# A change to a kernel

A Trainium2 kernel in raw Bass. Each change is traced through the code before it is run; then its result is given, and at the end why.

## The inputs

From the reference program:

~~~python
D_MODEL = 1024
BATCH = 1
SEQ = 512
DEPTH = 1
N_HEADS = 8
HEAD_DIM = 64
ATT_WIDTH = N_HEADS * HEAD_DIM
PATTERNS = ((128, 1), (512, 4), (2048, 16))
SSM_GROUPS = 16
SSM_GROUP_CH = 16
SSM_WIDTH = SSM_GROUPS * SSM_GROUP_CH
SSM_STATE = 64
D_FF = 2048
CONV_W = 3
IN_WIDTH = 3 * ATT_WIDTH + SSM_WIDTH + 2 * D_MODEL
EPS = 1e-6
NEG_INF = -1e30
DEPTH_2 = 2
MIX_WIDTH = D_MODEL
ATTN_HEADS = 8
ATTN_HEAD_DIM = 64
ATTN_DIM = ATTN_HEADS * ATTN_HEAD_DIM
CONV_DIM = D_MODEL // 4
CONV_WIDTH = 3
POOL_WINDOWS = (2, 4, 8, 16)
N_POOL_GROUPS = len(POOL_WINDOWS)
POOL_DIM = D_MODEL // 4
POOL_GD = POOL_DIM // N_POOL_GROUPS
D_FF_2 = 2816
Q_BLOCK = 128
RMS_EPS = 1e-6
SPLIT_SIZES = (ATTN_DIM, ATTN_DIM, ATTN_DIM, CONV_DIM, CONV_DIM, CONV_DIM, POOL_DIM)
IN_PROJ_WIDTH = sum(SPLIT_SIZES)
SPLIT_POINTS = tuple(int(v) for v in np.cumsum(SPLIT_SIZES)[:-1])
_drawn_inputs = setup_inputs
def setup_inputs(seed=0):
    out = dict(first_inputs(seed))
    for name, value in second_inputs(seed + 1).items():
        if name != "x":
            out[name + "_2"] = value
    return out
def setup_inputs(seed=0):
    import zlib
    import numpy as np
    out = dict(_drawn_inputs(seed))
    spreads = {}
    factors = {'g_mix': 8.0,
     'b_gate': 8.0,
     'a_re': 64.0,
     'a_im': 60.408,
     'log_dt': 64.0,
     'b_re': 64.0,
     'b_im': 64.0,
     'c_re': 64.0,
     'c_im': 64.0,
     'b_glu': 8.0,
     'g_ffn': 6.137,
     'b_conv': 8.0}
    for name, (base, spread) in spreads.items():
        noise = np.random.default_rng([zlib.crc32(name.encode()), seed]).standard_normal(out[name].shape)
        drawn = base * np.exp(spread * noise) if base else spread * noise
        out[name] = __import__('jax').numpy.asarray(drawn.astype(out[name].dtype))
    for name, factor in factors.items():
        out[name] = (out[name] * factor).astype(out[name].dtype)
    return out
~~~

## The kernel

This version passes the check below. Parts that the changes do not touch are left out, as marked.

~~~python
from collections import namedtuple
from contextlib import ExitStack
import concourse.bass as bass
from concourse import mybir
F32 = mybir.dt.float32
F32R = mybir.dt.float32r
ALU = mybir.AluOpType
ACT = mybir.ActivationFunctionType
P = 128
T = 512
D = 1024
DC = D // P
EPS = 1e-6
HEADS, HD = 8, 64
HEAD_PAIRS = HEADS // 2
TB = T // P
ATT_SCALE = HD ** -0.5
LAYERS = 2
# ... lines 19 to 23 left out
HALF2 = 11
# ... lines 25 to 57 left out
NORMS = 3 * LAYERS + 1
# ... lines 59 to 74 left out
def program(nc, d):
    ctx = ExitStack()
    with ctx:
# ... lines 78 to 88 left out
        h_hi = sb("h_hi", [P, HALF2, T], F32R)
        h_lo = sb("h_lo", [P, HALF2 + 1, T], F32R)
# ... lines 91 to 118 left out
        f_sq, gf_sq, f_acc, cross, cross_acc, gf_acc = (slot(n) for n in range(6))
# ... lines 120 to 171 left out
        banks = [ctx.enter_context(nc.psum_tensor(n, [P, T], F32)) for n in
                 ("unit_bank0", "unit_bank1", "stat_bank", "score0", "score1", "mix0", "mix1", "out_bank")]
        unit_bank, stat_bank, score, mix, out_bank = banks[0:2], banks[2], banks[3:5], banks[5:7], banks[7]
        square_sum, gf_sum, cross_sum = out_bank[:, 0:TB], mix[0][:, 0:TB], mix[0][:, TB:2 * TB]
        root_u = mix[0][:, 3 * TB:4 * TB]
        f_run, gf_run, cross_run = score[0][:], score[1][:], mix[0][:]
        first_f_run, first_gf_run = mix[0][:], mix[1][:]
        z_bank = banks[3:7]
        halves = (slice(0, T // 2), slice(T // 2, T))
        half_bank, half_rows = (unit_bank[1], unit_bank[0]), (stat_bank, mix[0])
        sum_bank = (mix[1], *score, unit_bank[0])
        root_last = out_bank[:, TB:2 * TB]
# ... lines 184 to 189 stand in the diff
        cols_loaded, masks_loaded = sem("cols_loaded"), sem("masks_loaded")
        ada_loaded = [sem(f"ada_loaded{i}") for i in range(DC)]
        second_loaded = [sem(f"second_loaded{i}") for i in range(DC)]
        third_loaded = sem("third_loaded")
        x0_sums, x0_root, x0_inverse, x0_spread = (
# ... lines 195 to 212 left out
        unit_done = sem("unit_done")
        taken = [sem(f"taken{i}") for i in range(2)]
# ... lines 215 to 223 left out
        fsq_ready = sem("fsq_ready")
        fsq_added = sem("fsq_added")
# ... lines 226 to 259 left out
        vec_step, act_step = sem("vec_step"), sem("act_step")
# ... lines 261 to 267 left out
        def tab(name, a=0, b=None):
            at, n = TABS[name]
            return tabs[:, at + a:at + (n if b is None else b)]
# ... lines 271 to 276 left out
        def ffn2(l, s, half=0):
# ... lines 278 to 289 left out
        def _(sp_eng):
# ... lines 291 to 296 left out
            def load_pairs(p0, w, first, pairs):
                n = w.shape[2]
                with e.Fori(0, pairs) as i:
# ... lines 300 to 420 left out
            for c in (*POOL_SUMS, DC - 1):
                if c in POOL_SUMS:
                    e.wait_ge(x_summed, DC + POOL_SUMS.index(c) + 1)
                else:
                    e.wait_ge(x_ready, DC * (NORMS - 1) + 1)
# ... lines 426 to 428 left out
        def _(e):
# ... lines 430 to 480 left out
            e.sem_inc(turn_ready, 1)
# ... lines 482 to 538 left out
        def _(e):
            def unit(p, s, hi, lo, ks, bank=None, first=0, before=None, signal=True, free=1, begin=True, end=True):
                bank = unit_bank[s] if bank is None else bank
                if signal is True or signal == "first":
                    e.wait_ge(lo_ready, 2 * p + s + 1)
                    e.wait_ge(taken[s], p + free)
                for n, k in enumerate(ks):
                    if before:
                        before(n)
                    wh = w_hi[:, s, (first + n) * P:(first + n + 1) * P]
                    wl = w_lo[:, s, (first + n) * P:(first + n + 1) * P]
                    last = n == len(ks) - 1
                    e.matmul(bank[:], wh, hi(k), start=begin and n == 0, stop=False)
                    e.matmul(bank[:], wh, lo(k), start=False, stop=False)
                    mm = e.matmul(bank[:], wl, hi(k), start=False, stop=end and last)
                if signal is True or signal == "last":
                    mm.then_inc(unit_done, 1)
# ... lines 556 to 559 left out
            def from_h(k):
                return h_hi[:, k, :]
            def from_h_lo(k):
                return h_lo[:, k, :]
            EIGHT = range(DC)
            def in_unit(p, s, free=1):
                unit(p, s, from_u, from_u_lo, EIGHT, free=free)
# ... lines 567 to 573 left out
            def group_rest(s, c, last=False):
                mm = e.matmul(group_bank[s][:], group_weights(s)[0][:, c * P:(c + 1) * P], u_lo[:, c, :], start=False,
                              stop=last)
                if last:
                    mm.then_inc(unit_done, 1)
            def group_low(s, c, last=False):
                mm = e.matmul(group_bank[s][:], group_weights(s)[1][:, c * P:(c + 1) * P], u_hi[:, c, :], start=False,
                              stop=last)
                if last:
                    mm.then_inc(unit_done, 1)
            def keep_warm(n, bank=score[0]):
                for _ in range(n):
                    e.matmul(bank[:, 0:P], tab("ident"), tab("ident"), start=True, stop=True)
            def token_sums(sums, src, first=True, last=True, blocks=range(TB)):
                for b in blocks:
                    mm = e.matmul(sums[:, b:b + 1], src[:, b * P:(b + 1) * P], tab("ones", 0, 1),
                                  start=first and b == 0, stop=last and b == TB - 1)
# ... lines 591 to 596 left out
            def spread(n, inv, bank):
                e.wait_ge(inverse_ready, n)
                for b in range(TB):
                    mm = e.matmul(bank[:, b * P:(b + 1) * P], inv[:, b:b + 1].broadcast_to([P, P]), tab("ident"),
                                  start=True, stop=True)
                mm.then_inc(spread_ready, 1)
            def third_high(p, c):
# ... lines 604 to 606 left out
                for w in (w_hi, w_lo):
                    e.matmul(unit_bank[0][:], w[:, 0, c * P:(c + 1) * P], u_hi[:, c, :],
                             start=c == 0 and w is w_hi, stop=False)
            def third_rest(p, early):
                for c in range(early):
                    e.matmul(unit_bank[0][:], w_hi[:, 0, c * P:(c + 1) * P], u_lo[:, c, :], start=False, stop=False)
                unit(p, 0, from_u, from_u_lo, range(early, DC), first=early, signal="last", begin=False)
            def first_units(q, inserts={}):
# ... lines 615 to 625 left out
                for c in EIGHT:
                    e.wait_ge(uhi_ready, DC * (1 + q) + c + 1)
                    for w in (first_hi, first_lo):
                        for s in range(2):
                            e.matmul(score[s][:], w[:, s, c * P:(c + 1) * P], u_hi[:, c, :],
                                     start=c == 0 and w is first_hi, stop=False)
# ... lines 632 to 636 left out
            def last_unit(r, p, n_k):
                def half_products(hf, inserts):
                    bank, cs = half_bank[hf], halves[hf]
# ... lines 640 to 644 left out
                    for k in range(n_k):
# ... lines 646 to 648 left out
                        e.matmul(bank[:, cs], wh, h_hi[:, k, cs], start=k == 0, stop=False)
                        e.matmul(bank[:, cs], wh, h_lo[:, k, cs], start=False, stop=False)
                        mm = e.matmul(bank[:, cs], wl, h_hi[:, k, cs], start=False, stop=k == n_k - 1)
# ... lines 652 to 657 left out
                def sums_of_rest(hf):
                    e.wait_ge(fsq_added, (DC - 1) * (r + 1))
                    sums(hf, f_acc, True)
                def sums_of_last(hf):
                    e.wait_ge(half_squared, hf + 1)
                    sums(hf, gf_sq, False).then_inc(half_summed, 1)
# ... lines 664 to 686 left out
            def first_norm():
# ... lines 688 to 691 left out
                first_units(FIRST_OF_NORM, {3: sums, 4: lambda: spread(1, inv_f, stat_bank),
                                            6: lambda: spread(2, inv_u, mix[1])})
            def norm(r, p):
                e.wait_ge(fsq_added, (DC - 1) * (r + 1))
                token_sums(square_sum, f_acc, last=False)
                keep_warm(3)
                e.wait_ge(fsq_ready, 2 * DC * r + 2 * (DC - 1) + 1)
                token_sums(square_sum, f_sq, first=False).then_inc(sums_ready, 1)
# ... lines 700 to 703 left out
                if r:
                    mm = token_sums(cross_sum, cross_acc)
                mm.then_inc(cross_sums, 1)
                keep_warm(4)
                first_units(FIRST_OF_NORM + r, {0: lambda: third_high(p, 0), 1: lambda: third_high(p, 1),
                                                6: lambda: spread(2 * r + 2, inv_u, out_bank)})
# ... lines 710 to 719 stand in the diff
                for i in range(TB):
                    mm = e.transpose(out_bank[:, i * P:(i + 1) * P], vT_st[:, i * P:(i + 1) * P], tab("ident"))
                mm.then_inc(done, 1)
            def mixer2(l):
                pm = mix2(l)
# ... lines 725 to 734 left out
                def head_pair(j):
# ... lines 736 to 757 left out
                    unit(pm + 2 * j + 1, 1, from_u, from_u_lo, range(DC // 2), signal="first", end=False)
# ... lines 759 to 761 left out
                    unit(pm + 2 * j + 1, 1, from_u, from_u_lo, range(DC // 2, DC), first=DC // 2, signal="last", begin=False)
# ... lines 763 to 782 left out
                with e.Fori(0, DC // 2) as i:
                    unit(pm + MIX2_IN + i, 0, from_h, from_h_lo, EIGHT,
                         before=cat_chunk)
                    unit(pm + MIX2_IN + i, 1, from_h, from_h_lo, EIGHT)
# ... lines 787 to 793 left out
            def turn_ada(m, bank, blocks):
                e.wait_ge(row_ready, m + 1)
                for b in range(blocks):
                    mm = e.transpose(bank[:, b * P:(b + 1) * P], ada_row[m][:, b * P:(b + 1) * P], tab("ident"))
                mm.then_inc(mod_turned, 1)
            def sum_rows(bank):
                e.wait_ge(ada_added, 6 * DC)
                for q in range(4):
                    mm = e.matmul(bank[32 * q:32 * q + 32, :], tab("ones", 0, 32), shift_sum[:, q * T:(q + 1) * T],
                                  start=True, stop=True)
                mm.then_inc(ada_used, 1)
            def reduce_ada(bank, added, src, n):
                e.wait_ge(ada_added, added)
                for c in range(n):
                    mm = e.matmul(bank[:, c:c + 1], src[:, c * P:(c + 1) * P], tab("ones", 0, 1), start=True,
# ... lines 809 to 811 left out
            for _ in range(8):
                e.matmul(mix[1][:], cols[:, 0:P], cols[:, 0:T], start=True, stop=True)
# ... lines 814 to 833 left out
            def both(product, c, ready=None, last=False):
                if ready is not None:
                    e.wait_ge(ready, c + 1)
                for s in range(2):
                    product(s, c, last) if last else product(s, c)
# ... lines 839 to 876 left out
            def inputs():
                e.wait_ge(B_ready, 4)
                e.wait_ge(us_chunked, 16 * 4 * STRIDE)
                for n, bank in enumerate((*score, *mix)):
                    for m in range(4):
                        i = 4 * (n % 2) + m
                        mm = e.matmul(bank[:, m * P:(m + 1) * P], B_turn[:, n // 2, i, :], us_chunk[:, i, :],
                                      start=True, stop=True)
                    mm.then_inc(bu_done, 1)
            def within_stride(n):
# ... lines 887 to 889 left out
                for m in range(4):
                    for part in range(2):
                        mm = e.matmul(stat_bank[0:32, m * P:(m + 1) * P], B_grown[:, part, 4 * n + m, 0, :],
                                      C_grown[:, part, 4 * n + m, 0:STRIDE, :].rearrange("p m c -> p (m c)"),
                                      start=part == 0, stop=part == 1)
                mm.then_inc(k_done, 1)
            def outputs(n):
# ... lines 897 to 900 left out
                for m in range(4):
                    i, at = 4 * n + m, m * P
                    e.matmul(stat_bank[:, at:at + P], within[:, i, :], us_chunk[:, i, :], start=True, stop=False)
                    for part in range(2):
                        mm = e.matmul(stat_bank[:, at + 1:at + P],
                                      C_grown[:, part, i, 1:STRIDE + 1, :].rearrange("p m c -> p (m c)"),
                                      states[:, part, i, 0:CHUNKS - 1], start=False, stop=part == 1)
# ... lines 908 to 918 left out
            def turn_probs(j, n):
# ... lines 920 to 923 left out
                for i in range(b + 1):
                    mm = e.transpose(mix[h][:, i * P:(i + 1) * P], nsc[:, h, i * P:(i + 1) * P], tab("ident"))
# ... lines 926 to 978 left out
            for c in EIGHT:
                p, s = MERGE1 + c // 2, c % 2
                unit(p, s, lambda k: h_hi[:, 5 + k, :], lambda k: h_lo[:, 4 + k, :], range(2),
                     bank=score[s], signal="first")
                unit(p, s, lambda k: h_hi[:, 7 + k, :], lambda k: h_lo[:, k, :], range(4), first=2,
                     signal="last")
            for c in EIGHT:
                unit(OUT1 + c // 2, c % 2, from_u, from_u_lo, EIGHT,
# ... lines 987 to 991 left out
            token_sums(square_sum, x_acc, last=False)
# ... lines 993 to 1001 left out
            for half in range(2):
                p0 = FFN1 + half * FFN1_HALF
                if half == 0:
                    unit(p0 + 1, 0, from_u, from_u_lo, EIGHT)
                    in_unit(p0 + 1, 1)
                with e.Fori(2 - 2 * half, HALF1) as i:
# ... lines 1008 to 1011 left out
                down(p0 + HALF1, HALF1 * half, HALF1)
            first_norm()
            for l in range(LAYERS):
                for s_ffn in range(2):
                    k_norm = 2 * s_ffn
                    for half in range(2):
                        p0 = ffn2(l, s_ffn, half)
                        if half == 0:
                            if l == 0 and s_ffn == 0:
                                unit(p0 + 1, 0, from_u, from_u_lo, EIGHT)
                            in_unit(p0 + 1, 1)
                        with e.Fori(2 - 2 * half, HALF2) as i:
                            in_unit(p0 + i, 0)
# ... lines 1025 to 1031 stand in the diff
                        last_unit(r, p, HALF2)
                    else:
                        norm(r, (ffn2(l + 1, 0) if s_ffn else mix2(l)) + 1)
                    if s_ffn == 0:
                        mixer2(l)
        @block.scalar
        def _(e):
# ... lines 1039 to 1041 left out
            def refill(p, s, n=D):
                if not isinstance(p, int) or p > 0:
                    e.wait_ge(unit_done, 2 * p + s - 1)
# ... lines 1045 to 1047 left out
            def square(q, c):
                if c >= 2:
                    e.wait_ge(sq_used, DC * q + c - 1)
                e.activation(sq[:, c % 2, :], x[:, c, :], ACT.Square).then_inc(sq_ready, 1)
            def token_root(out, src):
                e.activation(out, src, ACT.Sqrt, bias=eps[:], scale=1.0 / D).then_inc(root_ready, 1)
            def f_squares(p, s, part, c, g):
                e.wait_ge(taken[s], p + 2)
                settled()
                fc = part[:, bass.ds(c, 1), :].rearrange("p a t -> p (a t)")
                e.activation(f_sq, fc, ACT.Square).then_inc(fsq_ready, 1)
                if g is not None:
                    e.activation(gf_sq, fc, ACT.Square, scale=g(c)).then_inc(fsq_ready, 1)
# ... lines 1061 to 1063 left out
            def norm(r, p, part, g):
                ahead = r < NORMS - 1
                g = g if ahead else None
                def pair(i):
                    for s in range(2):
                        refill(p + i + 1, s, D if r in (2, 5) or r == 0 else RING)
                        f_squares(p + i, s, part, 2 * i + s, g)
                with e.Fori(0, DC // 2 - 2) as i:
# ... lines 1072 to 1079 left out
                f_squares(p, 0, part, DC - 2, g)
                if not ahead:
                    for hf, cs in enumerate(halves):
                        e.wait_ge(half_taken, hf + 1)
                        e.activation(gf_sq[:, cs], part[:, DC - 1, cs], ACT.Square).then_inc(half_squared, 1)
                        at = slice(2 * hf, 2 * hf + 2)
                        e.wait_ge(half_summed, hf + 1)
                        e.activation(root_last[:, at], square_sum[:, at], ACT.Sqrt, bias=eps[:],
                                     scale=1.0 / D).then_inc(half_root, 1)
# ... lines 1089 to 1091 left out
                        e.dma_start(d["out"][c][:, halves[1]], x[:, c, halves[1]]).then_inc(out_stored, 16)
                    for n, c in enumerate(PE_SUMS):
                        e.wait_ge(x_joined, n + 1)
                        e.activation(x[:, c, halves[1]], sum_bank[n][:, halves[1]], ACT.Copy).then_inc(x_copied, 1)
                        if n:
# ... lines 1097 to 1103 stand in the diff
                    e.wait_ge(x_ready, DC * r + c + 1)
                    gain = col("norm_g", 2 * r * DC + c)
                    e.activation(u_hi[:, c, :], x[:, c, :], ACT.Identity, scale=gain).then_inc(uhi_ready, 1)
                    if c == 0:
                        e.wait_ge(cross_sums, r + 1)
                        n = 2 * TB if r else TB
                        e.activation(totals[:, 0:n], mix[0][:, 0:n], ACT.Copy).then_inc(totals_ready, 1)
                    if c < DC - 2:
                        e.activation(u_all[:, c, :], x[:, c, :], ACT.Identity, scale=gain).then_inc(u_full, 1)
# ... lines 1113 to 1118 left out
            def first_norm(p):
                def high(p, s, c):
# ... lines 1121 to 1124 left out
                    e.activation(uc, xc, ACT.Identity, scale=final_gain[:, bass.ds(c, 1)]).then_inc(uhi_ready, 1)
                def squares(p, s, c):
                    high(p, s, c)
                    xc = x[:, bass.ds(c, 1), :].rearrange("p a t -> p (a t)")
                    e.activation(f_sq, xc, ACT.Square).then_inc(fsq_ready, 1)
                    e.activation(gf_sq, xc, ACT.Square, scale=col("g_final", c)).then_inc(fsq_ready, 1)
# ... lines 1131 to 1134 left out
                with e.Fori(0, DC // 2 - 2) as i:
# ... lines 1136 to 1151 left out
                e.activation(rstd[:], mix[1][:], ACT.Copy).then_inc(rstd_ready, 1)
# ... lines 1153 to 1168 left out
            for c in range(DC):
                e.activation(x_sq[:, c, :], x[:, c, :], ACT.Square).then_inc(x_squared, 1)
# ... lines 1171 to 1174 left out
            e.activation(root_x, score[1][:, 0:TB], ACT.Sqrt, bias=eps[:], scale=1.0 / D).then_inc(x0_root, 1)
# ... lines 1176 to 1188 left out
            for s in range(2):
                e.wait_ge(unit_done, s + 1)
                e.activation(us[:, s, :].rearrange("p (s k) -> p s k", s=STRIDE),
                             unit_bank[s].rearrange("p (k s) -> p s k", s=STRIDE), ACT.Copy).then_inc(taken[s], 1)
            def stage_q(bank):
                e.activation(q_st, bank[:], ACT.Copy, scale=-ATT_SCALE).then_inc(taken[0], 1)
            refill(in_pair(0, 1), 0)
            stage_q(group_bank[2])
            for n, bank in enumerate((score[0], *mix, out_bank)):
                e.wait_ge(B_turned, n + 1)
                e.activation(slot(12 + n), bank[:], ACT.Copy).then_inc(B_ready, 1)
            def gate(s, g):
                settled()
                e.activation(gates[:, bass.ds(g, 1), :].rearrange("p a t -> p (a t)"), unit_bank[s][:],
# ... lines 1203 to 1206 left out
            def heads(j):
                def exps(n):
                    b, h = divmod(n, 2)
                    W = (b + 1) * P
                    e.wait_ge(s_biased, 8 * j + n + 1)
                    e.activation(nsc[:, h, 0:W], nsc[:, h, 0:W], ACT.Exp, bias=stat[:, n:n + 1],
                                 scale=-1.0).then_inc(p_ready, 1)
                def divide(n):
                    b, h = divmod(n, 2)
                    W = (b + 1) * P
                    e.wait_ge(p_weighted, 8 * j + n + 1)
                    e.activation(nsc[:, h, 0:W], nsc[:, h, 0:W], ACT.Identity,
                                 scale=stat[:, 16 + n:17 + n]).then_inc(p_scaled, 1)
                last = j == HEAD_PAIRS - 1
                refill(in_pair(j, 1), 1)
                e.activation(k_st, unit_bank[1][:], ACT.Copy).then_inc(taken[1], 1)
                refill(in_pair(j, 2), 0)
                e.activation(vT_st, unit_bank[0][:], ACT.Copy).then_inc(taken[0], 1)
                if j:
                    take_out(j - 1)
                else:
                    for n, bank in enumerate((*score, *mix)):
                        e.wait_ge(bu_done, n + 1)
                        e.activation(f[:, n, :], bank[:], ACT.Copy).then_inc(bu_ready, 1)
                for n, (p, s) in enumerate(((2, 1), (3, 0), (3, 1), (4, 0))):
                    refill(in_pair(j, p), s)
                    if n < 3 or last:
                        gate(s if n < 3 else 0, 3 * j + n)
                    else:
                        e.wait_ge(s_done, 8 * j + 8)
                        stage_q(unit_bank[0])
# ... lines 1238 to 1241 left out
                    if last and n in (1, 2):
# ... lines 1243 to 1283 left out
            def squares_along(q, p0, refills):
# ... lines 1285 to 1294 left out
                for hf, cs in enumerate(halves):
# ... lines 1296 to 1299 left out
                    e.activation(sq[:, (DC - 1) % 2, cs], x[:, DC - 1, cs], ACT.Square).then_inc(x_half_squared, 1)
# ... lines 1301 to 1304 left out
            e.activation(root_f, square_sum, ACT.Sqrt, bias=eps[:], scale=1.0 / D).then_inc(x1_root, 1)
# ... lines 1306 to 1314 left out
            for half in range(2):
                p0 = FFN1 + half * FFN1_HALF
                def hidden1(i, first=False):
# ... lines 1318 to 1322 left out
                    else:
                        e.wait_ge(unit_done, 2 * (p0 + i) + 1)
# ... lines 1325 to 1346 left out
            for l in range(LAYERS):
                for s_ffn in range(2):
                    e.preload_act_table_set("silu_and_others")
                    r = 3 * l + 2 * s_ffn + 1
                    for half in range(2):
                        p0 = ffn2(l, s_ffn, half)
                        h0 = 16 + 44 * l + 22 * s_ffn + HALF2 * half
                        def hidden(i, n, ahead=True):
# ... lines 1355 to 1362 left out
                            e.wait_ge(hidden_ready, h0 - 16 + i + 1)
# ... lines 1364 to 1389 left out
                    for j in range(HEAD_PAIRS):
                        J = HEAD_PAIRS * l + j
                        def size(h, n):
                            b = WIDEST_FIRST[n]
                            W = (b + 1) * P
                            e.wait_ge(z_done, 8 * J + TB * h + n + 1)
                            e.activation(softp[:, b, 0:W], z_bank[b][:, 0:W], ACT.Abs).then_inc(act_step, 1)
                        def shrunk(h, n, step):
# ... lines 1398 to 1400 left out
                            e.activation(az, az, ACT.Exp, scale=-1.0).then_inc(act_step, 1)
# ... lines 1402 to 1441 left out
                    for m in range(2):
                        e.wait_ge(pool_done, 2 * l + m + 1)
                        settled()
                        e.activation(h_hi[:, 6 + m, :], score[m][:], ACT.Identity,
                                     scale=col("pool_scale", 2 * l + m)).then_inc(phi_ready, 1)
# ... lines 1447 to 1450 left out
        def _(e):
# ... lines 1452 to 1455 left out
            def passed():
                e.sem_inc(vec_passed, 1)
            def flat(ap):
                return ap.rearrange("p a t -> p (a t)")
            for free in (*taken, o_taken, o2_taken):
                e.sem_inc(free, 1)
# ... lines 1462 to 1468 left out
            e.sem_inc(prep_ready, 1)
# ... lines 1470 to 1556 left out
            def add_ada(k, loaded, added, src, halves, total):
# ... lines 1558 to 1560 left out
                for q, bank in enumerate(halves):
                    w = src[:, q * T:(q + 1) * T]
                    out = total[:, q * T:(q + 1) * T] if k == DC - 1 else bank[:]
                    if k:
                        e.scalar_tensor_tensor(out, w, c_act[:, k:k + 1], bank[:], ALU.mult, ALU.add).then_inc(ada_added, 1)
# ... lines 1566 to 1578 left out
            def take_half(half):
# ... lines 1580 to 1587 left out
                e.sem_inc(mod_ready, 1)
# ... lines 1589 to 1607 left out
            e.sem_inc(B_padded, 1)
# ... lines 1609 to 1671 left out
            def heads(j):
                def score_bias(n):
                    b, h = divmod(n, 2)
                    W = (b + 1) * P
# ... lines 1676 to 1679 left out
                def weigh(n):
                    b, h = divmod(n, 2)
                    W = (b + 1) * P
# ... lines 1683 to 1686 left out
                def take_probs(n):
# ... lines 1688 to 1691 left out
                    e.tensor_copy(pT(h, b).rearrange("p i t -> p (i t)"), mix[h][:, 0:(b + 1) * P]).then_inc(
# ... lines 1693 to 1702 left out
                for n in range(0, 2 * TB, 2):
# ... lines 1704 to 1715 left out
                    if n >= 4 and j == 0:
                        grow(C_grown, STRIDE + 1, per_state("c_re"), per_state("c_im"), True, (n // 2 - 2,), (4, 6))
                        if n == 6:
                            e.sem_inc(C_ready, 1)
# ... lines 1720 to 1751 left out
            for i in range(DC // 2):
                for s in range(2):
# ... lines 1754 to 1757 left out
                    e.wait_ge(unit_done, 2 * p + s + 1)
                    step(e.tensor_tensor(stat_bank[:], score[s][:], g_ssm, ALU.mult))
                    e.tensor_tensor(slot(25), unit_bank[s][:], g_att, ALU.mult).then_inc(taken[s], 1)
                    e.wait_ge(taken[s], p + 2)
                    e.tensor_tensor(out_bank[:], stat_bank[:], slot(25), ALU.add).then_inc(merged_ready, 1)
                    add_ada(c, 32, 0, ada_gate[:, c % 4, :], mix, gate_sum)
# ... lines 1764 to 1767 left out
            def take_update(p, s, c, gate):
                xc = flat(x[:, bass.ds(c, 1), :])
                e.wait_ge(unit_done, 2 * p + s + 1)
                e.scalar_tensor_tensor(xc, unit_bank[s][:], mod[:, bass.ds(gate + c, 1)], xc, ALU.mult,
                                       ALU.add).then_inc(taken[s], 1)
            def last_update(p, gate):
                c = DC - 1
                e.wait_ge(unit_done, 2 * p + 2)
                for cs, done in zip(halves, (x_half_taken, taken[1])):
                    e.scalar_tensor_tensor(x[:, c, cs], unit_bank[1][:, cs], mod[:, gate + c:gate + c + 1], x[:, c, cs],
                                           ALU.mult, ALU.add).then_inc(done, 1)
            step(e.memset(stat_bank[:], 0.0))
            for k in range(DC):
                add_ada(k, 64, 2 * DC, ada_shift[k % 3], (*score, *mix), shift_sum)
                if k:
# ... lines 1783 to 1785 left out
                    e.sem_inc(sq_used, 1)
# ... lines 1787 to 1789 left out
            def gated_update(p0, gate):
                with e.Fori(0, DC // 2) as i:
# ... lines 1792 to 1797 left out
            e.sem_inc(mod_ready, 1)
# ... lines 1799 to 1809 left out
            e.sem_inc(prep_ready, 1)
            for half in range(2):
                p0 = FFN1 + half * FFN1_HALF
                def hidden1(i, first=False):
# ... lines 1814 to 1829 left out
                    else:
                        e.wait_ge(unit_done, 2 * (p0 + i) + 2)
                        e.tensor_tensor(ffn_h, unit_bank[1][:], ffn_s, ALU.mult).then_inc(taken[1], 1)
# ... lines 1833 to 1837 left out
                if half == 0:
                    for i in range(1, HALF1):
                        for k in range(2 * i - 2, 2 * i if i <= DC // 2 else 2 * i - 2):
                            add_ada(k, 80, 6 * DC, ada_gate[:, k % 4, :], mix, gate2_sum)
# ... lines 1842 to 1844 left out
                else:
                    with e.Fori(0, HALF1) as i:
# ... lines 1847 to 1849 left out
            def last_halves(g):
# ... lines 1851 to 1859 left out
                def scale(hf, c, out, done):
# ... lines 1861 to 1866 left out
                for c in range(DC):
# ... lines 1868 to 1871 left out
                    scale(0, c, f[:, c, halves[0]], f_scaled)
                e.wait_ge(half_spread, 2)
                for c in range(DC - 1):
                    scale(1, c, f[:, c, halves[1]], f_scaled if c in POOL_SUMS else t_ready)
                c, cs = DC - 1, halves[1]
                step(e.scalar_tensor_tensor(unit_bank[1][:, cs], f[:, c, cs], g(c), half_rows[1][:, cs], ALU.mult,
                                            ALU.mult))
                e.tensor_tensor(x[:, c, cs], unit_bank[1][:, cs], x[:, c, cs], ALU.add).then_inc(x_ready, 1)
            def norm(r, p, take, part, g, update):
                ahead, crossed = r < NORMS - 1, 0 < r < NORMS - 1
                e.wait_ge(unit_done, 2 * p + 1)
# ... lines 1883 to 1885 left out
                if crossed:
                    e.memset(cross_run, 0.0)
# ... lines 1888 to 1890 left out
                def add_gf(c, out):
                    e.wait_ge(fsq_ready, 2 * (DC * r + c) + 2)
                    step(e.tensor_tensor(out, gf_run, gf_sq, ALU.add))
                def cross_of(c, fc):
                    settled()
                    step(e.scalar_tensor_tensor(cross, row(x, c), g(c), fc, ALU.mult, ALU.mult))
# ... lines 1897 to 1904 stand in the diff
                    if crossed and not direct:
# ... lines 1906 to 1914 stand in the diff
                        add_gf(c, gf_run)
                    e.sem_inc(fsq_added, 1)
                with e.Fori(0, DC // 2 - 1) as i:
                    turn = step.enter(i, 2 * ((2 if crossed else 0) + 1 + ahead))
                    for s in range(2):
                        chunk(p + i, s, 2 * i + s)
                step.at = turn + (DC // 2 - 1) * 2 * ((2 if crossed else 0) + 1 + ahead)
                p = p + DC // 2 - 1
                chunk(p, 0, DC - 2, 2)
                if not ahead:
                    last_halves(g)
                    return
# ... lines 1927 to 1932 stand in the diff
                for c in range(DC):
                    update(c)
                    if c == 5:
                        e.wait_ge(root_ready, 2 * r + 2)
                        e.reciprocal(inv_u, root_u).then_inc(inverse_ready, 1)
# ... lines 1938 to 1942 left out
            def take_x(p, s, c):
                xc = flat(x[:, bass.ds(c, 1), :])
                e.scalar_tensor_tensor(xc, unit_bank[s][:], mod[:, bass.ds(40 + c, 1)], xc, ALU.mult,
                                       ALU.add).then_inc(taken[s], 1)
            def take_f(p, s, c):
                fc = flat(f[:, bass.ds(c, 1), :])
                e.tensor_tensor(fc, unit_bank[s][:], fc, ALU.add).then_inc(taken[s], 1)
            def take_new(p, s, c):
                settled()
                e.tensor_copy(flat(f[:, bass.ds(c, 1), :]), unit_bank[s][:]).then_inc(taken[s], 1)
            def first_norm(p):
                e.wait_ge(unit_done, 2 * p + 1)
# ... lines 1955 to 1957 left out
                def chunk(p, s, c, own=True, final=False):
                    e.wait_ge(unit_done, 2 * p + s + 1)
# ... lines 1960 to 1965 left out
                    e.wait_ge(fsq_ready, 2 * c + 1)
                    step(e.tensor_tensor(f_acc if final else first_f_run, first_f_run, f_sq, ALU.add))
                    e.wait_ge(fsq_ready, 2 * c + 2)
                    step(e.tensor_tensor(gf_acc if final else first_gf_run, first_gf_run, gf_sq, ALU.add))
                    e.sem_inc(cross_ready if final else fsq_added, 1)
                with e.Fori(0, DC // 2 - 1) as i:
# ... lines 1972 to 1992 left out
            def post_norm(g):
                def update(c):
                    step(e.scalar_tensor_tensor(scaled_bank[c % 2][:], f[:, c, :], g(c), stat_bank[:], ALU.mult,
                                                ALU.mult))
                    e.tensor_tensor(x[:, c, :], scaled_bank[c % 2][:], x[:, c, :], ALU.add).then_inc(x_ready, 1)
# ... lines 1998 to 2008 stand in the diff
                        p0 = ffn2(l, s_ffn, half)
                        h0 = 16 + 44 * l + 22 * s_ffn + HALF2 * half
                        def hidden(i, first=False):
                            p, banks = p0 + i, score if first else unit_bank
                            done, at = (first_done, 2 * (FIRST_OF_NORM + r - 1)) if first else (unit_done, 2 * p)
# ... lines 2014 to 2019 left out
                            e.wait_ge(silu_ready, h0 + i + 1)
# ... lines 2021 to 2025 left out
                            e.wait_ge(hhi_ready, h0 + i + 1)
                            e.tensor_tensor(flat(h_lo[:, bass.ds(i, 1), :]), ffn_h,
                                            as32(flat(h_hi[:, bass.ds(i, 1), :])), ALU.subtract).then_inc(h_ready, 1)
                        if half == 0:
                            hidden(0, True)
# ... lines 2031 to 2037 stand in the diff
                    pm, r = mix2(l), 3 * l + 2
                    A, B = padded[:, 0, :], padded[:, 1, :]
                    Z = 16
                    lower, upper = slice(0, 64), slice(64, P)
# ... lines 2042 to 2063 left out
                    def take(p, s, out):
                        e.wait_ge(unit_done, 2 * p + s + 1)
                        e.tensor_tensor(out, unit_bank[s][:], rstd[:], ALU.mult).then_inc(taken[s], 1)
                    def take_q(j):
                        p = pm + 2 * j
                        e.wait_ge(unit_done, 2 * p + 1)
                        e.scalar_tensor_tensor(q_st, unit_bank[0][:], ATT_SCALE, rstd[:], ALU.mult,
# ... lines 2071 to 2074 left out
                    def head_pair(j):
                        J = HEAD_PAIRS * l + j
                        last = j == HEAD_PAIRS - 1
# ... lines 2078 to 2083 left out
                        def sum_kept(h, n):
# ... lines 2085 to 2087 left out
                            down = kept[:, b, 0:W][:, ::-1]
                            e.tensor_tensor_scan(down, carry[:, T - W:T][:, ::-1], down, 1e30, ALU.mult,
# ... lines 2090 to 2111 left out
                        def take_k():
                            take(pm + 2 * j + 2, 1, f[:, HEAD_PAIRS + 1, :] if last else k_st)
# ... lines 2114 to 2116 left out
                        take(pm + 2 * j + 1, 1, f[:, j, :])
# ... lines 2118 to 2121 left out
                        if last:
                            take(pm + 2 * j + 2, 0, f[:, HEAD_PAIRS, :])
# ... lines 2124 to 2127 left out
                        if last:
                            convolve(0)
                        take(pm + 2 * j + 3, 0, f[:, HEAD_PAIRS + 2, :] if last else vT_st)
                        if last:
# ... lines 2132 to 2139 left out
                    take(pm + 1, 0, vT_st)
# ... lines 2141 to 2146 left out
                    take(pm + 2 * HEAD_PAIRS + 1, 1, f[:, HEAD_PAIRS + 3, :])
# ... lines 2148 to 2159 left out
                    norm(r, pm + MIX2_IN, take_new, f, post_gain(r), post_norm(post_gain(r)))
# ... lines 2161 to 2245 left out
~~~

## The check

Each version is built for the chip and then run in the instruction-level simulator with its race detector on. The run must end, and the outputs must be finite and agree with the reference within bounds. A version can fail by a data race, a semaphore race, a deadlock, NaN or inf, wrong values, a read of memory that it has not written, or a refusal by the build. The simulator fills memory that was never written with NaN and refuses most reads of bytes that still belong to an earlier tile. The race detector takes semaphore waits and drains, with what follows from them, as order. Queue order serves between TensorE's matmuls and transposes, except in the row-tile case below; on another engine it does not order a compute instruction's write after an earlier compute instruction's read, whatever the distance. It also counts as data races, when nothing orders them, two engines on one PSUM bank and 32-partition quadrant, reads included; two matmuls from different row tiles of one tiling mode into one bank and quadrant; and two Pool instructions in which different Q7 cores both read or both write the same 16 partitions, the cores being counted from each operand's start partition. A wait on an engine's compute instruction covers its earlier compute instructions. Most reads of SBUF or PSUM bytes last written under another tensor's name are refused, padding included.

## Change 1, to the kernel above

~~~diff
--- before.py
+++ after.py
@@ -184,6 +184,9 @@
         carry = stat_bank
         x_ux = mix
         group_bank = (*unit_bank, score[1])
+        joined_bank = mix[1]
+        def last_bank(r):
+            return unit_bank[1] if r % 3 == 2 else joined_bank
         scaled_bank = (mix[1], unit_bank[1])
         consts_loaded = sem("consts_loaded")
         x_loaded = sem("x_loaded")
@@ -710,10 +713,15 @@
                 third_rest(p, THIRD_EARLY)
             def h_chunk(h0):
                 return lambda c: e.wait_ge(h_ready, h0 + c + 1)
-            def down(p0, h0, n_k, pairs=DC // 2):
-                with e.Fori(0, pairs) as i:
+            def down(p0, h0, n_k, pairs=DC // 2, joined=None):
+                looped = pairs if joined is None else pairs - 1
+                with e.Fori(0, looped) as i:
                     unit(p0 + i, 0, from_h, from_h_lo, range(n_k), before=h_chunk(h0))
                     unit(p0 + i, 1, from_h, from_h_lo, range(n_k))
+                if joined is not None:
+                    p = p0 + looped
+                    unit(p, 0, from_h, from_h_lo, range(n_k))
+                    unit(p, 1, from_h, from_h_lo, range(n_k), bank=joined_bank, begin=joined == 0, end=joined == 1)
             def turn_v(free, free_at, src_sem, src_at, done):
                 e.wait_ge(free, free_at)
                 e.wait_ge(src_sem, src_at)
@@ -1025,7 +1033,8 @@
                             in_unit(p0 + i, 1)
                         r = 3 * l + k_norm + 1
                         last = r == NORMS - 1 and half == 1
-                        down(p0 + HALF2, 16 + 44 * l + 22 * s_ffn + HALF2 * half, HALF2, DC // 2 - last)
+                        down(p0 + HALF2, 16 + 44 * l + 22 * s_ffn + HALF2 * half, HALF2, DC // 2 - last,
+                             half if r < NORMS - 1 else None)
                     if last:
                         p = p0 + HALF2 + DC // 2 - 1
                         unit(p, 0, from_h, from_h_lo, range(HALF2))
@@ -1097,7 +1106,11 @@
                             store(n - 1)
                     store(len(PE_SUMS) - 1)
                     return
-                f_squares(p, 1, part, DC - 1, g)
+                e.wait_ge(unit_done, 2 * p + 2)
+                e.wait_ge(fsq_added, (DC - 1) * (r + 1))
+                e.activation(f_sq, last_bank(r)[:], ACT.Square).then_inc(fsq_ready, 1)
+                e.wait_ge(taken[1], p + 2)
+                e.activation(gf_sq, part[:, DC - 1, :], ACT.Square, scale=g(DC - 1)).then_inc(fsq_ready, 1)
                 e.wait_ge(sums_ready, r + 1)
                 token_root(root_f, square_sum)
                 for c in range(DC):
@@ -1897,8 +1910,15 @@
                 def add_cross(out):
                     step(e.tensor_tensor(out, cross_run, cross, ALU.add))
                 def chunk(p, s, c, ahead_of_last=0):
+                    if ahead_of_last == 1:
+                        e.wait_ge(fsq_ready, 2 * (DC * r + c) + 1)
+                        e.tensor_copy(f[:, c, :], last_bank(r)[:]).then_inc(taken[s], 1)
+                        if crossed:
+                            e.wait_ge(taken[s], p + 2)
+                            cross_of(c, f[:, c, :])
+                        return
                     e.wait_ge(unit_done, 2 * p + s + 1)
-                    direct = crossed and take is take_new and ahead_of_last != 1
+                    direct = crossed and take is take_new
                     if direct:
                         cross_of(c, unit_bank[s][:])
                     take(p, s, c)
@@ -1906,9 +1926,7 @@
                         e.wait_ge(taken[s], p + 2)
                         cross_of(c, row(f, c))
                     if crossed:
-                        add_cross(cross_acc if ahead_of_last == 1 else cross_run)
-                    if ahead_of_last == 1:
-                        return
+                        add_cross(cross_run)
                     e.wait_ge(fsq_ready, 2 * DC * r + (2 if ahead else 1) * c + 1)
                     step(e.tensor_tensor(f_acc if ahead_of_last == 2 else f_run, f_run, f_sq, ALU.add))
                     if ahead:
@@ -1927,6 +1945,8 @@
                 chunk(p, 1, DC - 1, 1)
                 e.wait_ge(root_ready, 2 * r + 1)
                 e.reciprocal(inv_f, root_f).then_inc(inverse_ready, 1)
+                if crossed:
+                    add_cross(cross_acc)
                 add_gf(DC - 1, gf_acc)
                 e.sem_inc(cross_ready, 1)
                 e.wait_ge(spread_ready, 2 * r + 1)
@@ -1998,11 +2018,17 @@
                 return update
             first_norm(p0 + HALF1)
             for l in range(LAYERS):
-                def f_out(p0):
-                    with e.Fori(0, DC // 2) as i:
+                def f_out(p0, joined):
+                    with e.Fori(0, DC // 2 - joined) as i:
                         for s in range(2):
                             e.wait_ge(unit_done, 2 * (p0 + i) + s + 1)
                             take_new(p0 + i, s, 2 * i + s)
+                    if joined:
+                        p = p0 + DC // 2 - 1
+                        e.wait_ge(unit_done, 2 * p + 1)
+                        take_new(p, 0, DC - 2)
+                        e.wait_ge(unit_done, 2 * p + 2)
+                        e.sem_inc(taken[1], 1)
                 for s_ffn in range(2):
                     r = 3 * l + 2 * s_ffn + 1
                     for half in range(2):
@@ -2031,7 +2057,7 @@
                         with e.Fori(1 - half, HALF2) as i:
                             hidden(i)
                         if half == 0:
-                            f_out(p0 + HALF2)
+                            f_out(p0 + HALF2, r < NORMS - 1)
                     norm(r, p0 + HALF2, take_f, f, post_gain(r), post_norm(post_gain(r)))
                     if s_ffn:
                         continue
~~~

### Trace

1. The hunks, in order.
- H1: adds `joined_bank = mix[1]` and `last_bank(r)`, giving `unit_bank[1]` for r = 2, 5 and `mix[1]` otherwise.
- H2: TensorE `down` peels pair 3 when `joined` is given; unit s = 1 goes to `joined_bank`, `begin=joined == 0`, `end=joined == 1`.
- H3: passes `half` for r = 1, 3, 4 and `None` for r = 6 (`NORMS - 1` = 6).
- H4: ScalarE squares chunk 7 from `last_bank(r)` into `f_sq`, then from `part` into `gf_sq`; semaphores `unit_done`, `fsq_added`, `taken[1]`, `fsq_ready`.
- H5, H6: VectorE chunk 7 becomes a copy `last_bank(r)` to `f[:, 7, :]` plus `cross_of`; its `add_cross` leaves.
- H7: `add_cross(cross_acc)` follows the reciprocal.
- H8, H9: `f_out` with `joined` skips the copy of chunk 7 and does `sem_inc(taken[1], 1)`.

2. Unit counts. With `pairs` = 4 and `joined` set, `looped` = 3, so the loop covers p0..p0+2 and the tail covers p0+3: eight increments of `unit_done`, as before. For r = 6, half 0 runs 4 pairs, half 1 runs 3, and `f_out(..., False)` loops 4 times; both sides agree. The peeled s = 0 unit lacks `before=h_chunk(h0)`, but trip i = 0 already waited `h_ready` up to h0 + 11 on the same queue. For FFN1, `down` keeps `joined=None`.

3. Accumulation in `mix[1]`. Half 0: `start` on the first of 33 matmuls, no stop. Half 1: no start, stop on the last. The Trainium skill ("PSUM — Partial Sum Buffer") states that only TensorE changes the written-bits and that a starting matmul clears them over its own bank. Does a starting matmul hit `mix[1]` in between? Half 1 runs `in_unit` and `down` into `unit_bank`; `keep_warm` defaults to `score[0]`; `first_units` and `third_high` run only inside `norm`. None names `mix[1]`. The sum equals the old `take_new` plus `take_f`, apart from rounding. On VectorE, `hidden` and `f_out` name `score` and `unit_bank`; parts of `hidden` are left out.

4. `taken[1]` counts. It starts at 1 and gains one per s = 1 unit, so `p + 2` means unit p is taken. In `f_out` the `sem_inc` replaces the increment of the dropped `take_new`. Can a waiter be met by two increments? The previous increment (copy of unit p−1, value p+1) was awaited by TensorE's `wait_ge(taken[1], p + free)` before unit (p, 1) ran, and the `sem_inc` follows `wait_ge(unit_done, 2 * p + 2)`. The order is therefore fixed. The next user, `in_unit(p + 1, 1)`, writes `unit_bank[1]`, last read by that same awaited copy.

5. First write of `mix[1]` in half 0 against earlier users. For r = 3, 4 the prior `update` reads and writes `scaled_bank[0]` = `mix[1]` on VectorE (c = 0, 2, 4, 6). The peeled unit waits `taken[1]` ≥ p + 1, incremented by a later VectorE copy in `f_out`, and a wait on an engine's compute instruction covers its earlier compute instructions. For r = 1, ScalarE's `activation(rstd[:], mix[1][:], ACT.Copy)` and VectorE's `first_gf_run` come earlier; TensorE's `h_ready` waits pass through VectorE's `wait_ge(hhi_ready, ...)`, whose producer lines are left out but follow that copy in ScalarE's program, as `silu_ready` does. The bank is released.

6. ScalarE reading `last_bank(r)`. `wait_ge(unit_done, 2 * p + 2)` is met by the last matmul of unit (p, 1). For r = 2, 5 the mixer loop wrote `unit_bank[1]`; for r = 1, 3, 4 the joined unit wrote `mix[1]`. For r = 6 `if not ahead` returns first; r = 0 goes through `first_norm`. A PSUM fp32 input to `activation` is legal. VectorE's copy of the same bank waits `fsq_ready` ≥ 2(8r + 7) + 1: 31 for r = 1, 47 for r = 2, 95 for r = 5. Before it the count is 16r + 14 (30, 46, 94), so the square of the bank is the increment that meets it. The two readers never overlap, and the copy inherits `unit_done`.

7. The write of `f_sq`. The removed `f_squares` carried `taken[1]` and `settled()`; the body of `settled()` is left out. `f_sq` was last written by chunk 6's square and read by VectorE's `f_acc` add. The new wait is `fsq_added` ≥ 7(r + 1): `first_norm` gives 7 (its final chunk increments `cross_ready`), each norm gives 7 (chunks 0..6), so 14 at r = 1 and 42 at r = 5, matching TensorE's constant. Chunk 6's `sem_inc(fsq_added, 1)` follows the two `step(...)` adds that read `f_sq` and `gf_sq`; `step` is left out, and it likely waits for the instruction it wraps, ahead of this `sem_inc` line. That increment thus follows the reads of both `f_sq` and `gf_sq`.

8. The write of `gf_sq` and read of `part[:, 7, :]` = `f[:, 7, :]`. `wait_ge(taken[1], p + 2)` is met by the new copy's increment. `gf_sq`'s earlier reader, `add_gf(6, gf_run)`, precedes the `fsq_added` increment of step 7. `fsq_ready` reaches 16r + 16, which `add_gf(DC - 1, gf_acc)` awaits.

9. The copy into `f[:, 7, :]`. In FFN norms nothing now writes this row earlier in the FFN; the copy fills all 128 × 512 before `cross_of` (after `taken[s]` ≥ p + 2) and `update(7)` read it. Earlier readers include, for r > 1, the previous `update(7)` on VectorE, inside `step`, and ScalarE's previous `gf_sq` square, covered by the `fsq_ready` wait on a later ScalarE instruction. For r = 2, 5 the copy equals `take_new` minus `settled()`; mixer uses of `f` rows up to `HEAD_PAIRS + 3` = 7 precede many awaited VectorE increments in the chain to `unit_done`.

10. Later writers of the bank. `update(0)` writes `mix[1]` after `wait_ge(spread_ready, 2 * r + 1)`. The copy is covered because VectorE itself waits `taken[1]` ≥ p + 2 (all joined r are `crossed`) and `fsq_ready`; ScalarE's read is covered by the copy's wait. TensorE reuses `unit_bank[1]` only after `taken[1]`; `third_high` uses `unit_bank[0]`.

11. Cycles. Copy needs the ScalarE square; the square needs `unit_done` from TensorE, whose unit (p, 1) waits `taken[1]` ≥ p + 1 and so not this copy, and `fsq_added`, issued before chunk 7 on VectorE. TensorE's second `token_sums` waits 16r + 15, now available sooner. `gf_sq` waits the copy, which precedes `wait_ge(root_ready, 2 * r + 1)`. No loop closes.

12. The moved `add_cross(cross_acc)`. It reads `cross_run` (`mix[0]`) and `cross`, both written under `step`, and precedes `sem_inc(cross_ready, 1)`. Does another engine touch `mix[0]` between the root and this add? TensorE's `gf_sum`/`cross_sum` writes and ScalarE's `totals` copy hang on `cross_sums`; the wait at lines 700 to 703 is left out, and `cross_ready` is incremented after both accumulators for that consumer. The number and order of `step` calls is unchanged: `cross_of`, `add_cross`, `add_gf`; the loop's 2 × 4 per trip still holds since `ahead_of_last` = 0 there.

13. Weighing. No printed line yields an unordered pair, a miscount or a cycle. The riskiest new access is ScalarE's read of `last_bank(r)` beside VectorE's copy of that bank, closed by `e.wait_ge(fsq_ready, 2 * (DC * r + c) + 1)`; next is the write of `f_sq` without `settled()`, closed by `wait_ge(fsq_added, (DC - 1) * (r + 1))`. The remaining risk is a data race in the unprinted lines touching `mix[1]` between halves. The version is expected to pass.

Verdict before the run: it passes the check (chance of passing: 77 in 100).

### Result

The version passed the check.

## Why change 1 passed

A near version failed with a data race:

~~~text
PsumBankConflict: PSUM bank conflict (core 0): DVE READ(mix1) and the earlier Activation READ(mix1) both use PSUM bank 6, partitions 0-31, and nothing orders them: the earlier instruction is Activation instruction #473 and engine DVE is only synchronized with Activation instructions through #472.
Prior Instruction I-9568 : ACT Activation wait:S[fsq_added]>=14 out=[dt.float32@arena_set:[[13312, 128], [1, 512]]] in=[dt.float32@mix1_set:[[512, 128], [1, 512]], 0, 1, 0] func=ActivationFunctionType.Square  update:S[fsq_ready]++1
[cut]
~~~

From that version to this one (the hunks that bear on the fault; one other is left out):

~~~diff
--- before.py
+++ after.py
@@ -1110,5 +1110,6 @@
                 e.wait_ge(fsq_added, (DC - 1) * (r + 1))
                 e.activation(f_sq, last_bank(r)[:], ACT.Square).then_inc(fsq_ready, 1)
-                e.activation(gf_sq, last_bank(r)[:], ACT.Square, scale=g(DC - 1)).then_inc(fsq_ready, 1)
+                e.wait_ge(taken[1], p + 2)
+                e.activation(gf_sq, part[:, DC - 1, :], ACT.Square, scale=g(DC - 1)).then_inc(fsq_ready, 1)
                 e.wait_ge(sums_ready, r + 1)
                 token_root(root_f, square_sum)
@@ -1910,20 +1911,21 @@
                     step(e.tensor_tensor(out, cross_run, cross, ALU.add))
                 def chunk(p, s, c, ahead_of_last=0):
+                    if ahead_of_last == 1:
+                        e.wait_ge(fsq_ready, 2 * (DC * r + c) + 1)
+                        e.tensor_copy(f[:, c, :], last_bank(r)[:]).then_inc(taken[s], 1)
+                        if crossed:
+                            e.wait_ge(taken[s], p + 2)
+                            cross_of(c, f[:, c, :])
+                        return
                     e.wait_ge(unit_done, 2 * p + s + 1)
-                    bank = last_bank(r) if ahead_of_last == 1 else unit_bank[s]
-                    direct = crossed and (take is take_new or ahead_of_last == 1)
+                    direct = crossed and take is take_new
                     if direct:
-                        cross_of(c, bank[:])
-                    if ahead_of_last == 1:
-                        e.tensor_copy(f[:, c, :], bank[:]).then_inc(taken[s], 1)
-                    else:
-                        take(p, s, c)
+                        cross_of(c, unit_bank[s][:])
+                    take(p, s, c)
                     if crossed and not direct:
                         e.wait_ge(taken[s], p + 2)
                         cross_of(c, row(f, c))
                     if crossed:
-                        add_cross(cross_acc if ahead_of_last == 1 else cross_run)
-                    if ahead_of_last == 1:
-                        return
+                        add_cross(cross_run)
                     e.wait_ge(fsq_ready, 2 * DC * r + (2 if ahead else 1) * c + 1)
                     step(e.tensor_tensor(f_acc if ahead_of_last == 2 else f_run, f_run, f_sq, ALU.add))
~~~

The weak point is chunk 7 of `norm`: ScalarE squares `last_bank(r)` while VectorE copies that bank into `f`. The check counts two engines on one PSUM bank and quadrant as a race when nothing orders them, reads included. The Trainium skill ("PSUM — Partial Sum Buffer") reports the same pairing colliding on trn2, so message and page agree.

Here VectorE waits `fsq_ready` ≥ `2 * (DC * r + c) + 1`, which is 31 at r = 1. The count stands at 30 after chunk 6, so only the square of the bank meets it. ScalarE then waits `taken[1]` ≥ `p + 2` and takes `gf_sq` from `part[:, DC - 1, :]` in SBUF. `cross_of` reads `f`, not the bank.

The near version let VectorE start on `unit_done` alone. Its message names Activation #473, the Square of `mix1` waiting `fsq_added`>=14, which is 7 × (1 + 1), so r = 1; DVE was ordered only through #472. The DVE read is not named; it is likely `cross_of(c, bank[:])`, the first to touch the bank. The second square of the bank there was likely unordered too (not run).

The original kernel avoided this because `f_squares` read `part` in SBUF after `taken[s]`. The simulator pass settles nothing about the chip.

The trace in hindsight. Step 6 decided it: it found both readers of `last_bank(r)` and closed them with the `fsq_ready` wait; 31, 47, 95 against 30, 46, 94 recount correctly. Step 7's 14 matches the message. Two side claims are false, though neither conclusion falls. Step 3 says `first_units` runs only inside `norm`, but `first_norm` calls it too, with a `spread` into `mix[1]`; that call comes before the layer loop and so not between the halves. Step 12 says TensorE's `gf_sum`/`cross_sum` writes hang on `cross_sums`, but `mm.then_inc(cross_sums, 1)` follows those writes; only ScalarE's `totals` copy waits for it. Steps 3, 5, 7, 9 and 12 rested on left-out lines: parts of `hidden`, the `hhi_ready` producer, `step`, `settled()` and the `cross_ready` wait. The pass settles these for the checker: nothing disturbed `mix[1]` between the halves, and the `f_sq` write without `settled()` raised no race. Step 8 checked the `taken[1]` wait without noting that reading `part` also keeps ScalarE off the bank during the copy.

To carry over. When a change makes a second engine read a PSUM bank directly instead of its SBUF copy, list every access to that bank, TensorE's writes included, and check that semaphore waits and drains, with what follows from them, order each cross-engine pair on one quadrant, read against read included. Both engines waiting on the same matmul increment does not order them against each other.
